# A change to a kernel

A Trainium2 kernel in raw Bass. Each change is traced through the code before it is run; then its result is given, and at the end why.

## The inputs

From the reference program:

~~~python
D_MODEL = 1024
BATCH = 1
SEQ = 512
DEPTH = 2
N_A = DEPTH // 2
N_B = DEPTH - N_A
EPS = 1e-6
D_FF = ((8 * D_MODEL + 3 * 256 - 1) // (3 * 256)) * 256
SSM_EXPAND = 2
D_INNER = SSM_EXPAND * D_MODEL
SSM_HEADDIM = 64
SSM_HEADS = D_INNER // SSM_HEADDIM
SSM_STATE = 128
SSM_GROUPS = 4
SSM_HPG = SSM_HEADS // SSM_GROUPS
CONV_W = 4
SSD_CHUNK = 256
D_XBC = D_INNER + 2 * SSM_GROUPS * SSM_STATE
D_SSM_IN = D_INNER + D_XBC + SSM_HEADS
NSA_HEADS = 16
NSA_KV_HEADS = 4
NSA_GROUP = NSA_HEADS // NSA_KV_HEADS
NSA_HEAD_DIM = 64
CMP_BLOCK = 32
CMP_STRIDE = 16
CMP_HIDDEN = 256
SEL_BLOCK = 64
N_SEL = 16
WINDOW = 512
Q_BLOCK = 128
N_BRANCH = 3
D_NSA_Q = NSA_HEADS * NSA_HEAD_DIM + NSA_HEADS * N_BRANCH
D_KV = 6 * NSA_KV_HEADS * NSA_HEAD_DIM
ROPE_THETA = 500000.0
ROT_DIMS = NSA_HEAD_DIM // 4
DEPTH_2 = 1
CHUNK = 64
GDN_HEADS = 4
GDN_HEAD_DIM = 128
GDN_WIDTH = GDN_HEADS * GDN_HEAD_DIM
GDN_CONV = 4
SB_HEADS = 8
SB_HEAD_DIM = 64
SB_WIDTH = SB_HEADS * SB_HEAD_DIM
def setup_inputs(seed=0):
    out = dict(first_inputs(seed))
    for name, value in second_inputs(seed + 1).items():
        if name != "x":
            out[name + "_2"] = value
    return out
def setup_inputs(seed=0):
    import zlib
    import numpy as np
    out = dict(_drawn_inputs(seed))
    spreads = {}
    factors = {'cmp_pos_k': 6.69,
     'norm_mix_pre_2': 4.022,
     'gdn_norm_w_2': 59.022,
     'norm_mix_post_2': 19.195,
     'norm_ffn_pre_2': 54.252,
     'norm_ffn_post_2': 103.796}
    for name, (base, spread) in spreads.items():
        noise = np.random.default_rng([zlib.crc32(name.encode()), seed]).standard_normal(out[name].shape)
        drawn = base * np.exp(spread * noise) if base else spread * noise
        out[name] = __import__('jax').numpy.asarray(drawn.astype(out[name].dtype))
    for name, factor in factors.items():
        out[name] = (out[name] * factor).astype(out[name].dtype)
    return out
~~~

## The kernel

This version passes the check below. Parts that the changes do not touch are left out, as marked.

~~~python
from contextlib import ExitStack, contextmanager
import numpy as np
import concourse.bass as bass
from concourse import mybir
ALU = mybir.AluOpType
ACT = mybir.ActivationFunctionType
AX = mybir.AxisListType
F32 = mybir.dt.float32
F32R = mybir.dt.float32r
P = 128
T = 512
D = 1024
KC = D // P
TT = T // P
EPS = 1e-6
D_FF, D_INNER, SSM_HEADS, SSM_GROUPS = 2816, 2048, 32, 4
# ... lines 17 to 22 left out
def swiglu_units(layer):
    w_in, w_out, groups = f"ffn_w_in.{layer}", f"ffn_w_out.{layer}", [(0, 8), (8, 8), (16, 6)]
    hidden = [[(w_in, 0, KC, c0 + (g0 + t) * P, P) for t in range(n) for c0 in (0, D_FF)] for g0, n in groups]
    outs = [[(w_out, g0, n, o * P, P) for o in range(KC)] for g0, n in groups]
    return hidden[0] + hidden[1] + outs[0] + hidden[2] + outs[1] + outs[2]
def relu2_units():
    hidden = [[("w_ff1_2.0", 0, KC, (8 * g + t) * P, P) for t in range(8)] for g in range(4)]
    outs = [[("w_ff2_2.0", 8 * g, 8, o * P, P) for o in range(KC)] for g in range(4)]
    return hidden[0] + hidden[1] + outs[0] + hidden[2] + outs[1] + hidden[3] + outs[2] + outs[3]
def unit_list():
    units, at = [], {}
    def part(name, more):
        at[name] = len(units)
# ... lines 36 to 40 left out
    part("ssm_out", [("ssm_w_out.0", 8 * g, 8, o * P, P) for g in range(2) for o in range(KC)])
    part("ffn0", swiglu_units(0))
# ... lines 43 to 61 left out
    return units, at
COLS = {}
def column_list():
# ... lines 65 to 67 left out
    cols += [(n, 8) for n in ("pre_mix0", "post_mix0", "pre_ffn0", "post_ffn0", "pre_mix1", "post_mix1",
# ... lines 69 to 71 left out
    at = 0
    for name, w in cols:
        COLS[name] = (at, w)
        at += w
    return at
# ... lines 77 to 93 left out
def loop(eng, count, links, per):
    with eng.Fori(0, count) as i:
        start = links.n if links else 0
        if links:
            links.more = i * per
        yield i
    if links:
        assert links.n - start == per, (links.n - start, per)
        links.n, links.more = start + count * per, 0
def build(nc, dram):
    units, at = unit_list()
    NU = len(units)
    with ExitStack() as ctx:
# ... lines 107 to 120 left out
        mod = sbuf("mod", 112)
# ... lines 122 to 146 left out
        mod_ready, mod_used, mod_summed, mod_reduced, mod_done = (
            sem("mod_ready"), sem("mod_used"), sem("mod_summed"), sem("mod_reduced"), sem("mod_done"))
# ... lines 149 to 151 left out
        v_link, a_link = sem("v_link"), sem("a_link")
# ... lines 153 to 156 left out
        for n, (name, w) in enumerate([("pre_mix0", 8), *((f"ssm{g}", 4) for g in range(4)), ("post_mix0", 0),
                                       ("pre_ffn0", 8), ("post_ffn0", 0), ("pre_mix1", 8), ("post_mix1", 0),
# ... lines 159 to 163 left out
        splits, k = {}, 0
        for name, w in (("h_mix0", 8), ("ssm", 16), ("h_ffn0", 8), ("ffn0", 22), ("h_kv", 8), ("h_mix1", 8),
# ... lines 166 to 169 left out
        outputs, k = {}, 0
        for name, w in (("ssm", 16), ("ffn0", 24), ("o", 8), ("ffn1", 24), ("out2", 8), ("ffn2", 32)):
            outputs[name] = k
            k += w
        posts = {n: i for i, n in enumerate(("post_mix0", "post_ffn0", "post_mix1", "post_ffn1", "post_mix2",
                                             "post_ffn2"))}
        resid = {"mix0": 0, "ffn0": 8, "mix1": 16, "ffn1": 24, "mix2": 32, "ffn2": 40}
        def sa0(k0):
            return sum(w for name, w in (("ffn0", 22), ("ffn1", 22), ("ffn2", 32)) if splits[name] < k0)
# ... lines 179 to 183 left out
        def load_unit(sp, i, j, wait=True):
# ... lines 185 to 187 left out
        def prep(act, u, i=0):
            s = u % SLOTS
            if u >= NU:
                return
            act.wait_ge(raw_ready[s], i * 16 + 16 * (u // SLOTS + 1))
            if u >= SLOTS:
                act.wait_ge(unit_done, i * SLOTS + u - SLOTS + 1)
            act.activation(w_hi[s][:, :], raw[s][:, :], ACT.Identity).then_inc(hi_done, 1)
# ... lines 196 to 201 left out
        def product(pe, u, hi, lo, i=0, out=None, m=P, blocks=range(KC), src=0, inc=True):
            s = u % SLOTS
            out = G[u % 2] if out is None else out
# ... lines 205 to 228 left out
        def mod_load(act, g, i=0):
            g = i + g
            act.wait_ge(mod_used, g)
            act.dma_start(mod_w[:, :], dram["modw"][bass.ds(g * P, P), :]).then_inc(mod_ready, 16)
# ... lines 233 to 250 left out
        def mod_sum(v, link, g, i=0):
            g = i + g
            src = mod_w[:, :]
            v.wait_ge(mod_ready, g * 16 - 112)
            v.wait_ge(mod_reduced, g)
            link(v.tensor_scalar(mod_acc[:, :], src[:, 0:MODW], csil[:, 0:1], None, ALU.mult))
            for k in range(1, KC):
                ins = v.scalar_tensor_tensor(mod_acc[:, :], src[:, k * MODW:(k + 1) * MODW], csil[:, k:k + 1],
                                             mod_acc[:, :], ALU.mult, ALU.add)
                if k < KC - 1:
                    link(ins)
            ins.then_inc(mod_used, 1)
        def mod_reduce(pe, g, i=0):
            g = i + g
            pe.wait_ge(mod_used, g + 1)
            for b in range(2):
                ins = pe.matmul(modp[:, bass.ds(g * 2 + b, 1)] if not isinstance(g, int) else modp[:, 2 * g + b:2 * g + b + 1],
                                mod_acc[:, b * P:(b + 1) * P], ones1, start=True, stop=True)
            ins.then_inc(mod_reduced, 1)
        def mod_bias(v, g0, n, count):
            v.wait_ge(mod_reduced, count)
            b0 = COLS["mod_b0"][0]
            v.tensor_tensor(mod[:, 2 * g0:2 * (g0 + n)], modp[:, 2 * g0:2 * (g0 + n)],
                            cols[:, b0 + 2 * g0:b0 + 2 * (g0 + n)], ALU.add).then_inc(mod_done, 1)
# ... lines 275 to 346 left out
        def part_low(v, k, dst, i, hi=None):
            hi = u_hi[u_lo.index(dst)] if hi is None else hi
# ... lines 349 to 386 left out
        def residual_vector(v, link, name, gate, nth):
            n, q0 = norms[name]
            gate_times_gain(v, link, name, gate, nth) if gate is not None else link(v.tensor_copy(amul[:, :], col(name, n=8)))
            stat_diag(v, link, n)
            v.wait_ge(rb_done, n + 1)
            for i in range(KC):
                c = slice(i * T, (i + 1) * T)
                link(v.scalar_tensor_tensor(y[:, c], y[:, c], amul[:, i:i + 1], NRM[:, :], ALU.mult, ALU.mult))
                v.tensor_tensor(x[:, c], x[:, c], y[:, c], ALU.add).then_inc(x_done, 1)
        def pre_scalar(act, name, xs, k0, bcol):
            n, q0 = norms[name]
            for i in range(KC):
                act.wait_ge(x_done, xs + i + 1)
                stat_square(act, q0 + i, x[:, i * T:(i + 1) * T])
            stat_root(act, n, q0 + KC, D)
            h_scalar(act, k0, bcol, 0)
        def ffn_steps(groups, per):
            steps, u = [], 0
            order = [("H", 0), ("H", 1), ("O", 0)]
            for g in range(2, len(groups)):
                order += [("H", g), ("O", g - 1)]
            order.append(("O", len(groups) - 1))
            for kind, g in order:
                steps.append((kind, g, groups[g], u))
# ... lines 411 to 417 stand in the diff
                u1, m0 = u0 + du, mod_at(mods, hidden, outs)
                if kind == "H":
                    body = SLOTS // per
                    if outs:
                        pe.wait_ge(yo_done, y0 + outs)
                    def step(j, i=0, started=0):
                        for e in range(started, per):
                            u = u1 + j * per + e
                            if per == 2:
                                pe.wait_ge(sa_done if e == 0 else tn_done,
                                           i * body + (k0 + hidden + j if e else sa0(k0) + hidden + j + 1))
                            else:
                                pe.wait_ge(sa_done, i * body + sa0(k0) + hidden + j)
                            product(pe, u, h_hi, h_lo, i)
                        if mods is not None:
                            mod_reduce(pe, m0 + j, i * body)
                    if g == 0:
                        product_pair(pe, u1, h_hi, h_lo, k0 - KC)
                        if per == 2:
                            step(0, started=2)
                        for j in range(2 // per, body):
                            step(j)
                        with loop(pe, n // body - 1, None, 0) as i:
                            for j in range(body, 2 * body):
                                step(j, i)
                    else:
                        with loop(pe, n // body, None, 0) as i:
                            for j in range(body):
                                step(j, i)
                    hidden += n
                else:
                    pe.wait_ge(hl_done, k0 + sum(groups[:g + 1]))
                    pe.wait_ge(tn_done, k0 + hidden)
                    pe.wait_ge(sa_done, sa0(k0) + hidden + 1)
                    with loop(pe, 2, None, 0) as i:
# ... lines 453 to 460 stand in the diff
            for kind, g, n, du in ffn_steps(groups, per):
                u1, m0 = u0 + du, mod_at(mods, hidden, outs)
                if kind == "H":
                    body = SLOTS // per
                    with loop(act, n // body, None, 0) as i:
                        for j in range(body):
                            if mods is not None:
                                mod_load(act, m0 + j, i * body)
                            for e in range(per):
                                prep(act, u1 + j * per + e + 2, i)
                            k = k0 + hidden + j
                            unit_ready(act, u1 + j * per, i)
                            s = slice((k % 2) * T, (k % 2 + 1) * T)
                            act.activation(sq[:, s], G[(u1 + j * per) % 2][:, :],
                                           ACT.Silu if per == 2 else ACT.Relu).then_inc(sa_done, 1)
                            act.wait_ge(tn_done, i * body + k + 1)
                            act.activation(u_hi[g % 2][:, bass.ds(i * (body * T) + j * T, T)], tn[:, s],
                                           ACT.Identity).then_inc(hh_done, 1)
                    hidden += n
                else:
                    if g == len(groups) - 1:
                        for j in range(KC):
                            prep(act, u1 + j + 2)
                            if j >= 2:
                                post_square(act, name, j - 2, y0 + outs)
                        for j in range(KC - 2, KC):
                            post_square(act, name, j, y0 + outs)
# ... lines 488 to 495 stand in the diff
            hidden = outs = 0
            for kind, g, n, du in ffn_steps(groups, per):
                u1, m0 = u0 + du, mod_at(mods, hidden, outs)
                if kind == "H":
                    body = SLOTS // per
                    with loop(v, n // body, link, 7 * body if mods is not None else 0) as i:
                        for j in range(body):
                            if mods is not None:
                                mod_sum(v, link, m0 + j, i * body)
                            k = k0 + hidden + j
                            s = slice((k % 2) * T, (k % 2 + 1) * T)
                            v.wait_ge(sa_done, i * body + sa0(k0) + hidden + j + 2)
                            v.wait_ge(hl_done, i * body + k - 1)
                            if per == 2:
                                unit_ready(v, u1 + j * per + 1, i)
                                v.tensor_tensor(tn[:, s], sq[:, s], G[(u1 + 1) % 2][:, :], ALU.mult).then_inc(tn_done, 1)
                            else:
                                v.tensor_tensor(tn[:, s], sq[:, s], sq[:, s], ALU.mult).then_inc(tn_done, 1)
                            v.wait_ge(hh_done, i * body + k + 1)
                            d = bass.ds(i * (body * T) + j * T, T)
                            v.tensor_tensor(u_lo[g % 2][:, d], tn[:, s], u_hi[g % 2][:, d].bitcast(F32),
                                            ALU.subtract).then_inc(hl_done, 1)
                    hidden += n
                elif g == len(groups) - 1:
                    for j in range(KC):
                        add_output(v, u1 + j, 0, y[:, j * T:(j + 1) * T], False)
                        if j >= 2:
# ... lines 523 to 532 stand in the diff
        u_hi, u_lo = [], []
        for i in range(2):
            u_hi.append(sbuf(f"u_hi{i}", KC * T, F32R, scope=ffn))
            u_lo.append(sbuf(f"u_lo{i}", KC * T, F32R, scope=ffn))
        y = sbuf("y", KC * T, scope=ffn)
        ffn.close()
        first = ctx.enter_context(ExitStack())
        mod_first = [sbuf(f"mod_first{g}", KC * MODW, scope=first) for g in range(8)]
        first.close()
        mod_first_ready = [sem(f"mod_first_ready{g}") for g in range(8)]
        att = ctx.enter_context(ExitStack())
        h1_hi, h1_lo = u_hi[0], u_lo[0]
        sbuf("att_below", 2 * KC * T, scope=att)
        ksel, kwin = sbuf("ksel", 2 * T, scope=att), sbuf("kwin", 2 * T, scope=att)
        vsel, vwin = sbuf("vsel", 2 * T, scope=att), sbuf("vwin", 2 * T, scope=att)
        rope = sbuf("rope", 2 * T, scope=att)
        kcmp, vcmp = sbuf("kcmp", 2 * NCMP, scope=att), sbuf("vcmp", 256, scope=att, parts=NCMP)
        hid = sbuf("hid", 4 * 124, scope=att)
# ... lines 551 to 574 left out
        uk, ug, uq, uo = at["kv"], at["gates"], at["q"], at["o"]
# ... lines 576 to 646 left out
        def nsa_kv_scalar(act, link):
            act.dma_start(cw1[:, :], dram["cw1"][0:P, :]).then_inc(w1_ready, 16)
            k0 = splits["h_mix1"]
            for t in range(12):
                prep(act, uk + t + 2)
# ... lines 652 to 666 left out
            prep(act, ug + 2)
# ... lines 668 to 719 left out
        def nsa_tensor(pe):
# ... lines 721 to 779 left out
            for o in range(KC):
                if o == 0:
                    pe.wait_ge(ol_done, 8)
                if o >= 2:
                    pe.wait_ge(yo_done, outputs["o"] + o - 1)
                product(pe, uo + o, h_hi, h_lo)
        def nsa_scalar(act, link):
            def query(t):
                prep(act, uq + t + 2)
# ... lines 789 to 819 left out
            for o in range(KC):
                prep(act, uo + o + 2)
                if o >= 2:
                    post_square(act, "post_mix1", o - 2, outputs["o"])
            for o in range(KC - 2, KC):
                post_square(act, "post_mix1", o, outputs["o"])
# ... lines 826 to 916 left out
        uG, uH, uA = at["gdn"], at["gdn_gate"], at["gdn_ab"]
# ... lines 918 to 1036 left out
        def gdn_scalar(act, link):
            for t in range(17):
                prep(act, uG + t + 2)
# ... lines 1040 to 1210 left out
        uS = at["sb"]
# ... lines 1212 to 1267 left out
        def sb_scalar(act, link):
            for t in range(12):
                prep(act, uS + t + 2)
# ... lines 1271 to 1343 left out
        uC = at["sc"]
# ... lines 1345 to 1353 left out
        def sc_scalar(act):
            k0 = splits["sc"]
            for t in range(4):
                for e in range(3):
                    prep(act, uC + 3 * t + e + 2)
# ... lines 1359 to 1383 left out
        uM, uO2 = at["mix"], at["out2"]
        def mix_tensor(pe):
# ... lines 1386 to 1399 left out
            for o in range(KC):
                if o == 0:
                    pe.wait_ge(sg_done, 24)
                if o >= 2:
                    pe.wait_ge(yo_done, outputs["out2"] + o - 1)
                product(pe, uO2 + o, u_hi[0], u_lo[0])
        def mix_scalar(act):
            k0 = splits["mix2"]
            for o in range(KC):
                for b in range(3):
                    n = 3 * o + b
                    prep(act, uM + 5 * o + b + 2)
# ... lines 1412 to 1415 left out
                prep(act, uM + 5 * o + 5)
                prep(act, uM + 5 * o + 6)
                part_high(act, k0 + o, u_hi[0], o)
            for o in range(KC):
                prep(act, uO2 + o + 2)
                if o >= 2:
                    post_square(act, "post_mix2", o - 2, outputs["out2"])
            for o in range(KC - 2, KC):
                post_square(act, "post_mix2", o, outputs["out2"])
# ... lines 1425 to 1465 left out
        ub, ux = at["ssm_bc"], at["ssm_xz"]
        def conv(v, link, src, out, name, i0, taps, bias, fin, dyn=None):
            def w(k):
                a = COLS[name][0] + k
                if dyn is None:
                    return cols[:, a + taps * i0:a + taps * i0 + 1]
                return cols[:, bass.ds(dyn * taps + a, 1)]
            if bias is None:
# ... lines 1474 to 1482 left out
        def ssm_tensor(pe):
            product_pair(pe, 0, h_hi, h_lo, 0, m=(SSM_HEADS, P))
            for t in range(8):
# ... lines 1486 to 1492 left out
                if t in (3, 7):
                    mod_reduce(pe, 8 + t // 4)
# ... lines 1495 to 1510 left out
            def pair(i, j, last=False):
# ... lines 1512 to 1516 left out
                pe.wait_ge(cs_done, t + 9)
                pe.wait_ge(xdt_done, t + 1)
                for s in range(TT):
                    ins = pe.transpose(B4[:, s * P:(s + 1) * P], xss[:, j * T + s * P:j * T + (s + 1) * P], ident)
                ins.then_inc(xt_mm, 1)
                pe.wait_ge(xdt_done, t + 2)
                pe.wait_ge(m_done, t * 2 + 2)
                pe.wait_ge(y_done, t + 1)
                pe.wait_ge(cb_done, 16)
                for s, (o, w) in enumerate(SEG):
                    for hh in range(2):
                        ins = pe.matmul(Y[j][64 * hh:64 * hh + 64, s * P:T],
                                        xdt[j][:, s * P + 64 * hh:s * P + 64 * hh + 64],
                                        seg[:, hh * 1280 + o:hh * 1280 + o + w],
                                        start=(s == 0), stop=(s == 3))
                        if s == TT - 1:
                            ins.then_inc(y_mm, 1)
# ... lines 1534 to 1540 stand in the diff
            with loop(pe, 7, None, 0) as i:
                for j in range(2):
                    pair(i, j)
            pair(7, 0)
            pair(7, 1, last=True)
            def sums(g):
                stat_sums(pe, *norms[f"ssm{g}"], 4)
            def back(g):
                stat_back(pe, norms[f"ssm{g}"][0], (tn_done, splits["ssm"] + 4 * g))
            sums(0)
            back(0)
            sums(1)
            back(1)
            sums(2)
            for o in range(2 * KC):
                g = o // KC
                pe.wait_ge(hl_done, splits["ssm"] + KC * (g + 1))
# ... lines 1558 to 1563 stand in the diff
                    sums(3)
                if o == 2:
                    back(3)
        def ssm_scalar(act, link):
            prep(act, 2)
            act.activation(nega[0:32, 0:1], col("a_log", parts=32), ACT.Exp).then_inc(dt_a, 1)
            act.wait_ge(dt_v, 2)
            act.activation(dts[:, T:2 * T], dts[:, T:2 * T], ACT.Exp, scale=-1.0).then_inc(dt_a, 1)
            act.wait_ge(dt_a, 2)
            act.activation(dts[:, T:2 * T], dts[:, T:2 * T], ACT.Ln, bias=1.0).then_inc(dt_a, 1)
            act.wait_ge(dt_v, 6)
            act.dma_start(dram["acs"], dts[:, 2 * T:3 * T]).then_inc(acs_out, 16)
            for t in range(8):
                prep(act, ub + t + 2)
                if t in (0, 4):
                    mod_load(act, 8 + t // 4)
                act.wait_ge(conv_done, t + 1)
                act.activation(bc[:, t * T:(t + 1) * T], cv[:, (t % 2) * T:(t % 2 + 1) * T], ACT.Silu).then_inc(cs_done, 1)
            act.wait_ge(acs_out, 16)
            act.wait_ge(cb_mm, 16)
            with loop(act, 8, None, 0) as i:
                for j in range(2):
                    t = i * 2 + j
# ... lines 1587 to 1593 stand in the diff
                    act.wait_ge(y_done, t + 1)
                    act.activation(xss[:, j * T:(j + 1) * T], cv[:, j * T:(j + 1) * T], ACT.Silu).then_inc(cs_done, 1)
                    for hh in range(2):
                        act.wait_ge(seg_done, t * 2 + hh + 2)
                        sg = seg[:, hh * 1280:(hh + 1) * 1280]
                        act.activation(sg, sg, ACT.Exp).then_inc(exp_done, 1)
                    unit_ready(act, ux + 2 * j + 1, i)
                    act.activation(zs[:, j * T:(j + 1) * T], G[(ux + 1) % 2][:, :], ACT.Silu).then_inc(zs_done, 1)
            act.wait_ge(y2_done, XS_TILES + 1)
            for g in range(SSM_GROUPS):
                n, q0 = norms[f"ssm{g}"]
                for k in range(4):
                    stat_square(act, q0 + k, ybuf[:, (4 * g + k) * T:(4 * g + k + 1) * T])
                stat_root(act, n, q0 + 4, 512)
                if g >= 2:
                    prep(act, at["ssm_out"] + 2 * g - 2)
                for k in range(4 * g, 4 * g + 4):
# ... lines 1611 to 1618 stand in the diff
                post_square(act, "post_mix0", o, KC)
        def ssm_vector(v, link):
            unit_ready(v, 0)
            v.tensor_scalar(dts[:, 0:T], G[0][0:32, :], col("dt_bias", parts=32), None, ALU.add).then_inc(dt_v, 1)
            v.wait_ge(dt_v, 1)
            v.scalar_tensor_tensor(dts[:, T:2 * T], dts[:, 0:T], -1.0, dts[:, 0:T], ALU.mult, ALU.max).then_inc(dt_v, 1)
            v.wait_ge(dt_a, 1)
            v.tensor_scalar(nega[0:32, 1:2], nega[0:32, 0:1], -1.0, None, ALU.mult).then_inc(dt_v, 1)
            v.wait_ge(dt_a, 3)
            v.scalar_tensor_tensor(dts[:, T:2 * T], dts[:, 0:T], 0.0, dts[:, T:2 * T], ALU.max, ALU.add).then_inc(dt_v, 1)
            v.wait_ge(dt_v, 4)
            v.tensor_scalar(dts[:, 0:T], dts[:, T:2 * T], nega[0:32, 1:2], None, ALU.mult).then_inc(dt_v, 1)
            v.wait_ge(dt_v, 5)
            v.tensor_tensor_scan(dts[:, 2 * T:3 * T], const_row_ones, dts[:, 0:T], 0.0, ALU.mult, ALU.add).then_inc(dt_v, 1)
            for t in range(8):
                u = ub + t
                unit_ready(v, u)
                if t >= 2:
                    v.wait_ge(cs_done, t - 1)
                conv(v, link, G[u % 2][:, :], cv[:, (t % 2) * T:(t % 2 + 1) * T], "conv_w", 16 + t, 4,
                     col("conv_b", 16 + t), conv_done)
                if t in (2, 6):
                    mod_sum(v, link, 8 + t // 4)
            v.wait_ge(dt_t, 2)
            v.tensor_copy(dtok[:, :], B4[:, 0:P]).then_inc(dt_v, 1)
            v.tensor_copy(atok[:, :], B4[:, P:2 * P]).then_inc(dt_v, 1)
            for g in range(SSM_GROUPS):
                for s, (o, w) in enumerate(SEG):
                    v.wait_ge(cb_mm, 4 * g + s + 1)
                    src = (B5, B6, B4, NRM)[s][:, 0:w]
                    a = g * 1280 + o
                    ins = v.tensor_tensor(cbm[:, a:a + P], src[:, 0:P], cst("tri"), ALU.mult)
                    if w > P:
                        ins = v.tensor_copy(cbm[:, a + P:a + w], src[:, P:w])
# ... lines 1653 to 1659 stand in the diff
                    v.wait_ge(cs_done, t + 7)
                    src = G[ux % 2][:, :]
                    conv(v, link, src, cv[:, j * T:(j + 1) * T], "conv_w", 0, 4,
                         cols[:, bass.ds(t + COLS["conv_b"][0], 1)], conv_done, dyn=t)
                    v.wait_ge(acs_in, t * 16 + 16)
                    for hh in range(2):
                        v.wait_ge(y_mm, t * 2 + hh) if (j or hh) else v.wait_ge(y_mm, t * 2 + 1)
                        for s, (o, w) in enumerate(SEG):
                            ins = v.tensor_scalar(seg[:, hh * 1280 + o:hh * 1280 + o + w],
                                                  acsb[:, j * 2 * T + hh * T + s * P:j * 2 * T + (hh + 1) * T],
                                                  atok[:, bass.ds(t * 2 + (s * 32 + hh), 1)], 0.0,
                                                  ALU.subtract, ALU.min)
                        ins.then_inc(seg_done, 1)
                    for hh in range(2):
                        v.wait_ge(exp_done, t * 2 + hh + 1)
                        sg = seg[:, hh * 1280:(hh + 1) * 1280]
                        v.tensor_tensor(sg, sg, cbm[:, bass.ds((i // 2) * 1280, 1280)], ALU.mult).then_inc(m_done, 1)
                    v.wait_ge(xt_mm, t + 1)
                    if j:
                        v.wait_ge(y_mm, t * 2 - 1)
                    else:
                        v.wait_ge(y_mm, t * 2 + 1)
                    v.tensor_tensor(xdt[j][:, :].rearrange("p (s h d) -> p s h d", s=TT, h=2),
# ... lines 1683 to 1689 stand in the diff
                    v.scalar_tensor_tensor(cv[:, j * T:(j + 1) * T], xss[:, j * T:(j + 1) * T],
                                           cols[:, bass.ds(t + COLS["ssm_d"][0], 1)], (B5, B6)[j][:, :],
                                           ALU.mult, ALU.add).then_inc(y_done, 1)
                    v.wait_ge(y_done, t + 2)
                    v.wait_ge(zs_done, t + 2)
                    v.tensor_tensor(ybuf[:, bass.ds(t * T, T)], cv[:, j * T:(j + 1) * T], zs[:, j * T:(j + 1) * T],
                                    ALU.mult).then_inc(y2_done, 1)
            def output(o):
                add_output(v, at["ssm_out"] + o, o, y[:, (o % KC) * T:(o % KC + 1) * T], o < KC)
            for g in range(SSM_GROUPS):
                n, q0 = norms[f"ssm{g}"]
                stat_diag(v, link, n)
                if g == 2:
                    output(0)
                if g == 3:
                    output(2)
                v.wait_ge(rb_done, n + 1)
                for k in range(4 * g, 4 * g + 4):
                    kk = splits["ssm"] + k
                    full_ready(v, kk)
                    v.scalar_tensor_tensor(tn[:, (kk % 2) * T:(kk % 2 + 1) * T], ybuf[:, k * T:(k + 1) * T],
                                           col("ssm_norm", k), NRM[:, :], ALU.mult, ALU.mult).then_inc(tn_done, 1)
                    part_low(v, kk, u_lo[k // 8], k % 8)
                if g == 2:
# ... lines 1714 to 1719 stand in the diff
        block = ctx.enter_context(nc.Block())
        @block.sync
        def _(sp):
            sp.dma_start(cols[:, :], dram["cols"]).then_inc(cols_ready, 16)
            sp.dma_start(x[:, :].rearrange("p (k t) -> p k t", k=KC), dram["x"]).then_inc(x_loaded, 16)
            sp.dma_start(const[:, :], dram["const"]).then_inc(loaded, 16)
            for j in range(SLOTS):
                load_unit(sp, 0, j, wait=False)
            full = NU // SLOTS
            with sp.Fori(1, full) as i:
                for j in range(SLOTS):
                    load_unit(sp, i, j)
            for u in range(full * SLOTS, NU):
                load_unit(sp, u // SLOTS, u % SLOTS)
            sp.wait_ge(x_done, 6 * KC)
            sp.dma_start(dram["out"], x[:, :]).then_inc(out_done, 16)
            sp.wait_ge(out_done, 16)
# ... lines 1737 to 1745 left out
        @block.scalar
        def _(act):
            link = Links(act, a_link)
            for ahead in (zs_done, sa_done):
                act.sem_inc(ahead, 1)
            for g in range(8):
                mod_first_load(act, g)
            act.wait_ge(cols_ready, 16)
            act.activation(csil[:, :], col("c", n=8), ACT.Silu).then_inc(S("c_done"), 1)
            act.wait_ge(x_loaded, 16)
            for q in range(KC):
                stat_square(act, q, x[:, q * T:(q + 1) * T])
            stat_root(act, 0, KC, D)
            prep(act, 0)
            prep(act, 1)
            act.wait_ge(mod_done, 1)
            h_scalar(act, 0, modcol(0), 0)
# ... lines 1763 to 1769 stand in the diff
            nsa_kv_scalar(act, link)
            nsa_scalar(act, link)
            residual_scalar(act, "post_mix1")
            pre_scalar(act, "pre_ffn1", resid["mix1"], splits["h_ffn1"], modcol(88))
            ffn_scalar(act, at["ffn1"], [8, 8, 6], 2, splits["ffn1"], outputs["ffn1"], "post_ffn1")
            residual_scalar(act, "post_ffn1")
            zero = lambda i: col("zero", i)
            pre_scalar(act, "pre_mix2", resid["ffn1"], splits["h_mix2"], zero)
            gdn_scalar(act, link)
            sb_scalar(act, link)
            sc_scalar(act)
            mix_scalar(act)
            residual_scalar(act, "post_mix2")
            pre_scalar(act, "pre_ffn2", resid["mix2"], splits["h_ffn2"], zero)
            ffn_scalar(act, at["ffn2"], [8, 8, 8, 8], 1, splits["ffn2"], outputs["ffn2"], "post_ffn2")
            residual_scalar(act, "post_ffn2")
        @block.vector
        def _(v):
            link = Links(v, v_link)
            for ahead in (xdt_done, y_done, seg_done, y2_done):
                v.sem_inc(ahead, 1)
            v.wait_ge(cols_ready, 16)
            v.wait_ge(S("c_done"), 1)
            for g in range(8):
                mod_first_sum(v, link, g)
                if g == 6:
                    v.wait_ge(loaded, 16)
                    stat_diag(v, link, 0)
            mod_bias(v, 0, 8, 8)
# ... lines 1799 to 1812 stand in the diff
            nsa_kv_vector(v, link)
            nsa_vector(v, link)
            residual_vector(v, link, "post_mix1", 80, 3)
            one_plus_scale(v, link, "pre_ffn1", 96, 3)
            stat_diag(v, link, norms["pre_ffn1"][0])
            h_vector(v, norms["pre_ffn1"][0], splits["h_ffn1"], modcol(88))
            ffn_vector(v, link, at["ffn1"], [8, 8, 6], 2, splits["ffn1"], outputs["ffn1"], "post_ffn1")
            residual_vector(v, link, "post_ffn1", 104, 3)
            zero = lambda i: col("zero", i)
            link(v.tensor_copy(amul[:, :], col("pre_mix2", n=8)))
            stat_diag(v, link, norms["pre_mix2"][0])
            h_vector(v, norms["pre_mix2"][0], splits["h_mix2"], zero)
            gdn_vector(v, link)
            sb_vector(v, link)
            sc_vector(v, link)
            mix_vector(v, link)
            residual_vector(v, link, "post_mix2", None, 0)
            link(v.tensor_copy(amul[:, :], col("pre_ffn2", n=8)))
            stat_diag(v, link, norms["pre_ffn2"][0])
            h_vector(v, norms["pre_ffn2"][0], splits["h_ffn2"], zero)
            ffn_vector(v, link, at["ffn2"], [8, 8, 8, 8], 1, splits["ffn2"], outputs["ffn2"], "post_ffn2")
            residual_vector(v, link, "post_ffn2", None, 0)
        @block.tensor
        def _(pe):
            pe.sem_inc(y_mm, 1)
            pe.wait_ge(cols_ready, 16)
            for g in range(8):
                if g == 3:
                    stat_sums(pe, 0, 0, KC)
                if g == 7:
                    pe.wait_ge(loaded, 16)
                    stat_back(pe, 0)
                mod_first_reduce(pe, g)
            ssm_tensor(pe)
            residual_tensor(pe, "post_mix0", (tn_done, splits["h_ffn0"]))
# ... lines 1848 to 1854 stand in the diff
            stat_back(pe, n, (x_done, 2 * KC))
            nsa_kv_tensor(pe)
            nsa_tensor(pe)
            residual_tensor(pe, "post_mix1", (ol_done, 8))
            n, q0 = norms["pre_ffn1"]
            stat_sums(pe, n, q0, KC)
            stat_back(pe, n, (x_done, 3 * KC))
            ffn_tensor(pe, at["ffn1"], [8, 8, 6], 2, splits["ffn1"], outputs["ffn1"])
            residual_tensor(pe, "post_ffn1", (tn_done, splits["h_mix2"]))
            n, q0 = norms["pre_mix2"]
            stat_sums(pe, n, q0, KC)
            stat_back(pe, n, (x_done, 4 * KC))
            gdn_tensor(pe)
            sb_tensor(pe)
            sc_tensor(pe)
            mix_tensor(pe)
            residual_tensor(pe, "post_mix2", (br_done, 24))
# ... lines 1872 to 1874 left out
            ffn_tensor(pe, at["ffn2"], [8, 8, 8, 8], 1, splits["ffn2"], outputs["ffn2"])
            residual_tensor(pe, "post_ffn2", (tn_done, splits["ffn2"]))
def kernel(**inputs):
# ... lines 1878 to 1893 left out
    units, at = unit_list()
# ... lines 1895 to 1977 left out
~~~

## The check

Each version is built for the chip and then run in the instruction-level simulator with its race detector on. The run must end, and the outputs must be finite and agree with the reference within bounds. A version can fail by a data race, a semaphore race, a deadlock, NaN or inf, wrong values, a read of memory that it has not written, or a refusal by the build. The simulator fills memory that was never written with NaN and refuses most reads of bytes that still belong to an earlier tile.

## Change 1, to the kernel above

~~~diff
--- before.py
+++ after.py
@@ -411,7 +411,9 @@
                 u += groups[g] * per if kind == "H" else KC
             return steps
         def mod_at(mods, hidden, outs):
-            return None if mods is None else mods + hidden + outs // 2
+            return None if mods is None else mods + hidden + outs
+        def output_mods(mods, g):
+            return 0 if mods is None or g > 1 else (4, 3)[g]
         def ffn_tensor(pe, u0, groups, per, k0, y0, mods=None):
             hidden = outs = 0
             for kind, g, n, du in ffn_steps(groups, per):
@@ -453,8 +455,8 @@
                         for j in range(4):
                             pe.wait_ge(yo_done, i * 4 + y0 + outs + j - 1)
                             product(pe, u1 + j, u_hi[g % 2], u_lo[g % 2], i, blocks=range(n))
-                            if mods is not None and g < 2 and j % 2:
-                                mod_reduce(pe, m0 + j // 2, i * 2)
+                            if j < output_mods(mods, g):
+                                mod_reduce(pe, m0 + j, i * output_mods(mods, g))
                     outs += KC
         def ffn_scalar(act, u0, groups, per, k0, y0, name, mods=None):
             hidden = outs = 0
@@ -488,8 +490,8 @@
                     else:
                         with loop(act, 2, None, 0) as i:
                             for j in range(4):
-                                if mods is not None and g < 2 and j % 2 == 0:
-                                    mod_load(act, m0 + j // 2, i * 2)
+                                if j < output_mods(mods, g):
+                                    mod_load(act, m0 + j, i * output_mods(mods, g))
                                 prep(act, u1 + j + 2, i)
                     outs += KC
         def ffn_vector(v, link, u0, groups, per, k0, y0, name, mods=None):
@@ -523,10 +525,10 @@
                             post_sum(v, name, j - 1)
                     outs += KC
                 else:
-                    with loop(v, 2, link, 14 if mods is not None and g < 2 else 0) as i:
+                    with loop(v, 2, link, 7 * output_mods(mods, g)) as i:
                         for j in range(4):
-                            if mods is not None and g < 2 and j % 2:
-                                mod_sum(v, link, m0 + j // 2, i * 2)
+                            if j < output_mods(mods, g):
+                                mod_sum(v, link, m0 + j, i * output_mods(mods, g))
                             add_output(v, u1 + j, 0, y[:, bass.ds(i * (4 * T) + j * T, T)], g == 0, i)
                     outs += KC
         ffn = ctx.enter_context(ExitStack())
@@ -1534,7 +1536,6 @@
                 if not last:
                     pe.wait_ge(zs_done, t + 2)
                     product(pe, u + 1, h_hi, h_lo, i)
-                mod_reduce(pe, 10 + j, i * 2)
             pe.wait_ge(conv_done, 8)
             product(pe, ux, h_hi, h_lo)
             product(pe, ux + 1, h_hi, h_lo)
@@ -1558,6 +1559,8 @@
                 if o >= 2:
                     pe.wait_ge(yo_done, o - 1)
                 product(pe, at["ssm_out"] + o, u_hi[g], u_lo[g])
+                if 3 <= o < 13:
+                    mod_reduce(pe, 7 + o)
                 if o == 0:
                     back(2)
                 if o == 1:
@@ -1587,7 +1590,6 @@
                     act.wait_ge(seg_done, t * 2 + 1)
                     act.dma_start(acsb[:, j * 2 * T:(j + 1) * 2 * T].rearrange("p (h t) -> p h t", h=2),
                                   dram["acs"][bass.ds(t * 2, 2), :].unsqueeze(0).to_broadcast([P, 2, T])).then_inc(acs_in, 16)
-                    mod_load(act, 10 + j, i * 2)
                     prep(act, ux + 2 * j + 2, i)
                     prep(act, ux + 2 * j + 3, i)
                     act.wait_ge(conv_done, t + 9)
@@ -1611,8 +1613,11 @@
                     part_high(act, splits["ssm"] + k, u_hi[k // 8], k % 8)
                 if g >= 2:
                     prep(act, at["ssm_out"] + 2 * g - 1)
-            for o in range(4, 2 * KC):
-                prep(act, at["ssm_out"] + o + 2)
+            for o in range(3, 2 * KC):
+                if o < 13:
+                    mod_load(act, 7 + o)
+                if o >= 4:
+                    prep(act, at["ssm_out"] + o + 2)
                 if o >= KC + 2:
                     post_square(act, "post_mix0", o - KC - 2, KC)
             for o in range(KC - 2, KC):
@@ -1653,7 +1658,7 @@
                     ins.then_inc(cb_done, 1)
             v.wait_ge(dt_v, 8)
             v.wait_ge(cb_done, 16)
-            with loop(v, 8, link, 2 * (7 + 3)) as i:
+            with loop(v, 8, link, 2 * 3) as i:
                 for j in range(2):
                     t = i * 2 + j
                     unit_ready(v, ux + 2 * j, i)
@@ -1683,7 +1688,6 @@
                                     B4[:, :].rearrange("p (s h d) -> p s h d", s=TT, h=2),
                                     dtok[:, :].rearrange("p (s h) -> p s h", s=TT)[:, :, bass.ds(t * 2, 2)]
                                     .unsqueeze(3).to_broadcast([P, TT, 2, 64]), ALU.mult).then_inc(xdt_done, 1)
-                    mod_sum(v, link, 10 + j, i * 2)
                     v.wait_ge(y_mm, t * 2 + 3)
                     v.wait_ge(cs_done, t + 9)
                     v.wait_ge(y2_done, t + 1)
@@ -1714,6 +1718,8 @@
                     output(1)
             for o in range(3, 2 * KC):
                 output(o)
+                if o < 13:
+                    mod_sum(v, link, 7 + o)
                 if o >= KC + 2:
                     post_sum(v, "post_mix0", o - KC - 1)
         const_row_ones = cst("onesf", parts=32, w=1).to_broadcast([32, T])
@@ -1763,7 +1769,7 @@
             ssm_scalar(act, link)
             residual_scalar(act, "post_mix0")
             pre_scalar(act, "pre_ffn0", resid["mix0"], splits["h_ffn0"], modcol(24))
-            ffn_scalar(act, at["ffn0"], [8, 8, 6], 2, splits["ffn0"], outputs["ffn0"], "post_ffn0", 26)
+            ffn_scalar(act, at["ffn0"], [8, 8, 6], 2, splits["ffn0"], outputs["ffn0"], "post_ffn0", 20)
             nsa_load(act)
             residual_scalar(act, "post_ffn0")
             pre_scalar(act, "pre_mix1", resid["ffn0"], splits["h_kv"], modcol(48))
@@ -1799,14 +1805,14 @@
             one_plus_scale(v, link, "pre_mix0", 8, 1)
             h_vector(v, 0, 0, modcol(0))
             ssm_vector(v, link)
-            mod_bias(v, 8, 16, 26)
+            mod_bias(v, 8, 12, 20)
             residual_vector(v, link, "post_mix0", 16, 2)
             one_plus_scale(v, link, "pre_ffn0", 32, 2)
             stat_diag(v, link, norms["pre_ffn0"][0])
             h_vector(v, norms["pre_ffn0"][0], splits["h_ffn0"], modcol(24))
-            ffn_vector(v, link, at["ffn0"], [8, 8, 6], 2, splits["ffn0"], outputs["ffn0"], "post_ffn0", 26)
-            mod_bias(v, 24, 32, 56)
-            residual_vector(v, link, "post_ffn0", 40, 2)
+            ffn_vector(v, link, at["ffn0"], [8, 8, 6], 2, splits["ffn0"], outputs["ffn0"], "post_ffn0", 20)
+            mod_bias(v, 20, 36, 56)
+            residual_vector(v, link, "post_ffn0", 40, 3)
             one_plus_scale(v, link, "kv_norm", 56, 3)
             stat_diag(v, link, norms["pre_mix1"][0])
             h_vector(v, norms["pre_mix1"][0], splits["h_kv"], modcol(48))
@@ -1848,7 +1854,7 @@
             n, q0 = norms["pre_ffn0"]
             stat_sums(pe, n, q0, KC)
             stat_back(pe, n, (x_done, KC))
-            ffn_tensor(pe, at["ffn0"], [8, 8, 6], 2, splits["ffn0"], outputs["ffn0"], 26)
+            ffn_tensor(pe, at["ffn0"], [8, 8, 6], 2, splits["ffn0"], outputs["ffn0"], 20)
             residual_tensor(pe, "post_ffn0", (tn_done, splits["h_kv"]))
             n, q0 = norms["pre_mix1"]
             stat_sums(pe, n, q0, KC)
~~~

### Trace

1. Hunks in order.
- `mod_at` becomes `mods + hidden + outs`, and the new `output_mods` gives 4, 3 or 0.
- The three ffn O-steps (PE, ACT, v) do `output_mods` groups per trip. They touch `mod_w`, `mod_acc`, `modp`, `mod_ready`, `mod_used`, `mod_reduced` and the link count.
- PE `pair` loses `mod_reduce`; the ssm output loop gains `mod_reduce(pe, 7 + o)` for o = 3..12.
- The ACT ssm loop loses `mod_load`; the output loop now starts at o = 3 and gains it.
- The v ssm loop loses `mod_sum`, its link count becomes 2*3, and the output loop gains `mod_sum(v, link, 7 + o)`.
- ffn0 base goes 26 to 20, `mod_bias` is (8,12,20) then (20,36,56), and the `post_ffn0` nth goes 2 to 3.

2. Is every group covered once? First phase 0..7, bc phase 8 and 9, output loop 10..19. In ffn0 the order is H0, H1, O0, H2, O1, O2. H0: 20..27. H1: 20+8 = 28..35. O0: 20+16+0 = 36; trip 0 gives 36..39, trip 1 (i*4) gives 40..43. H2: 20+16+8 = 44..49. O1: 20+22+8 = 50; trip 0 gives 50..52, trip 1 (i*3) gives 53..55. O2 gives none, by `g > 1`. The total is 56, which fits `mod` at 112 columns. The three engines use identical formulas.

3. Do the link counts hold? `mod_sum` links one `tensor_scalar` plus k = 1..6, so 7. O0: 4*7 = 28 = `7 * output_mods`; O1: 21. The ssm loop had 2*(7+3), so conv takes 3, and now 2*3. ffn1 and ffn2 pass mods None, so the count is 0, no branch evaluates `m0 + j`, and the assert in `loop` agrees.

4. Semaphore values at the seams. For group 10, ACT waits `mod_used` 10 (group 9 summed). v waits `mod_ready` 10*16-112 = 48, which is loads 8, 9, 10, and `mod_reduced` 10. For group 20: 208 = 13 loads of 16. Each load waits for the previous sum, which itself waited for the previous load, so only one DMA is in flight on `mod_ready`. The skill's warning about two DMAs sharing one semaphore is not met.

5. Does the ssm output loop deadlock? PE at o = 3: `yo_done` 2, product 3, then `mod_reduce(10)` waits `mod_used` 11. v at o = 3: `output(3)` needs product 3, which precedes the reduce, then `mod_sum(10)` needs load 10, which ACT issued at its o = 3. ACT at o = 4: load 11 waits sum 10, then prep of unit 6. Units 4 and 5 were prepared in the g = 3 branch, so output 3 never needs the blocked prep. Middle trip o = 7: load 14 waits sum 13, which follows output 6; unit 6 was prepared at o = 4. In general, load 7+o needs output o-1, whose unit was prepared at o-3. The cycle stays open.

6. Do `post_sum` and `post_square` close one? v at o = 10 does output 10, sum 17, then `post_sum(…, 1)`. The body of `post_sum` is left out; suppose it needs square 1. ACT makes that at o = 11, after load 18, which waits `mod_used` 18. Sum 17 supplies that before `post_sum` on v. The square needs output 9, already done. Prep at o = 11 covers unit 13; with SLOTS = 4 (suggested by body) it needs unit 9 finished. At o = 12, sum 19 precedes `post_sum` 3, and square 3 at ACT o = 13 has no load ahead of it. Had `mod_sum` followed `post_sum`, this would have stuck; it does not.

7. Does removal in the ssm loop uncover a hazard? The old PE wait on `mod_used` also said that v had read B4.
- B4: the next transpose waits `xdt_done` at (t+1)+1. With the initial 1, that means xdt(t) is complete. Closed.
- `seg`: `y_mm` starts at 1, so y(t-1) hh0 gives 2t and hh1 gives 2t+1, exactly the waits `t * 2 + hh`; j = hh = 0 takes 2t+1.
- `xdt[j]`: reader y(t-2) gives 2t-1, and `t * 2 - 1` is waited when j = 1; j = 0 takes more.
- `Y[j]`: `y_done` t+1 means y(t-1) done, so the t-2 read is over.
- G: `zs_done` t+2 frees the second product's bank. The wait for the first lies in lines 1512-1516, left out and unaltered.

8. The old ACT wait `mod_used` also held ACT behind v.
- `acsb`: `seg_done` 2t+1 means seg(t-1) is complete, so the t-2 half is free and the earlier DMA has been consumed.
- `xss[j]`: `y_done` t+1 covers the D-term, and v took `xt_mm` before that term.
- `zs[j]` was last read by y2(t-2). v waits `y2_done` t before the y(t-1) increment, and ACT waits `y_done` t+1, so the read is ordered through v.
- `cv[j]` on v: y2(t) is seen by v's `y2_done` wait in pair t+1, before conv of t+2. The ACT read is covered by `cs_done` t+7.
First trip t = 0 uses the seeded 1s; last trip t = 15 ends at `y2_done` 17 = XS_TILES+1 if XS_TILES is 16.

9. ffn O-steps. At O0 j = 0, v does `mod_sum(36)` before `add_output`, needing load 36 and reduce 35, the last of H1. PE's product j comes before its reduce and needs a unit prepared at j-2. ACT load j waits sum j-1, which v does after output j-2 only. Trip 1 of O1 at 53 has the same shape. No cycle appears.

10. Are `mod` columns ready before use? The second bias writes 16..39. Uses before ffn0 are gate 16..23, shift 24..31, scale 32..39, all inside. Gate 40..47 now belongs to the third bias (40..111), and `residual_vector(…, 40, 3)` follows it with the third `mod_done`. ACT's `modcol(24)` read comes after x_done increments issued by v once `mod_done` 2 was taken.

11. PSUM. Is `modp` read while PE writes it? The second bias waits `mod_reduced` 20, and reduce 20 waits sum 20, which v issues after the bias. The placement of `modp` is left out. From o = 3 on, PE has passed `back(3)`, so the group norms' root and diagonal reads are behind it; the outputs read G. Each reduce uses start and stop, so it carries no accumulation. `mod_w` and `mod_acc` already ran beside `u_hi`, `u_lo` and `y` in ffn0. The rewrite of `mod_acc` waits `mod_reduced`, and that of `mod_w` waits `mod_used`.

12. Weighing: counts, seams and removed waits all close. The riskiest new access is `mod_reduce(pe, 7 + o)` between products, with `mod_acc` guarded by `v.wait_ge(mod_reduced, g)` and progress kept by `mod_sum` standing before `post_sum`. What remains is the unseen bank of `modp` and the body of `post_sum`. The forecast is that the version passes.

Verdict before the run: it passes the check (chance of passing: 89 in 100).

### Result

The version passed the check. It also gave the right result on a Trainium2 chip.

## Why change 1 passed

A near version failed with a data race:

~~~text
RaceCondition: Single-core race (core 0)
READ(mod) without proper synchronization with prior op WRITE(mod) which is DVE instruction #984, but this READ is only synchronized with DVE instructions through #981.
Prior Instruction I-5679 : DVE TensorTensor wait:S[mod_reduced]>=56 out=[dt.float32@mod_set+40:[[112, 128], [1, 72]]] in=[dt.float32@B7_set+40:[[512, 128], [1, 72]], dt.float32@cols_set+48:[[483, 128], [1, 72]]] op=AluOpType.add  update:S[mod_done]++1
[cut]
~~~

From that version to this one:

~~~diff
--- before.py
+++ after.py
@@ -1813,5 +1813,5 @@
             ffn_vector(v, link, at["ffn0"], [8, 8, 6], 2, splits["ffn0"], outputs["ffn0"], "post_ffn0", 20)
             mod_bias(v, 20, 36, 56)
-            residual_vector(v, link, "post_ffn0", 40, 2)
+            residual_vector(v, link, "post_ffn0", 40, 3)
             one_plus_scale(v, link, "kv_norm", 56, 3)
             stat_diag(v, link, norms["pre_mix1"][0])
~~~

The easiest place to break was the `post_ffn0` gate. `mod_bias(v, 8, 12, 20)` now fills columns 16 to 39 of `mod`, where the old `mod_bias(v, 8, 16, 26)` filled 16 to 47. Columns 40 to 47, the `post_ffn0` gate, therefore come from `mod_bias(v, 20, 36, 56)`, the third `mod_done` increment. The call `residual_vector(v, link, "post_ffn0", 40, 3)` asks for that third count.

The near version keeps 2 there. Its message names the write as `mod_set+40` with 72 columns, waiting for `S[mod_reduced]>=56`. That is exactly the third bias, columns 40 to 111. The read is synchronized only through DVE #981, while the write is #984. The read is very likely the gate read in `gate_times_gain`, whose body is not printed. In the old kernel the count 2 was enough because the second bias wrote columns 40 to 47.

The rule comes from the message and a skill page. Same-engine Vector order does not make a read after a write safe, so a wait or an explicit drain must cover the producing write.

The rest holds by counts. The groups run 10 to 19 in the output loop and 20 to 55 in ffn0, and the links are 28 and 21 per trip for the two output steps. `mod_sum` stands before `post_sum`, so the load that ACT must pass is always released.

The trace in hindsight. The forecast was right. Step 10 decided it: it assigns columns 40 to 47 to the third bias and ties `residual_vector(…, 40, 3)` to the third `mod_done`. 

Step 6 rested on the unprinted body of `post_sum` and a supposed SLOTS of 4. Step 7 left one G wait to unprinted lines, step 8 supposed that XS_TILES is 16, and step 11 left open the placement of `modp`. The message shows the bias reading B7, and the pass and the chip result show no fault from any of these.

To carry over. When a change moves the boundary between two partial writes of one table, list for each reader which write now fills its columns, and check that its semaphore count names that write, even when reader and writer share the Vector engine.
